# A change to a kernel

A Trainium2 kernel in raw Bass. Each change is traced through the code before it is run; then its result is given, and at the end why.

## The inputs

From the reference program:

~~~python
D_MODEL = 2048
BATCH = 1
SEQ = 512
DEPTH = 1
SGU_WIDTH = D_MODEL
SGU_GROUPS = 8
SGU_GROUP_DIM = SGU_WIDTH // SGU_GROUPS
SGU_CHUNK = 128
GLA_HEADS = 4
GLA_KEY_WIDTH = D_MODEL // 2
GLA_VALUE_WIDTH = D_MODEL
GLA_HEAD_K = GLA_KEY_WIDTH // GLA_HEADS
GLA_HEAD_V = GLA_VALUE_WIDTH // GLA_HEADS
GLA_GATE_RANK = 16
GLA_GATE_TEMP = 16.0
GLA_CHUNK = 64
PEER_HEADS = 8
PEER_N_KEYS = 128
PEER_N_EXPERTS = PEER_N_KEYS * PEER_N_KEYS
PEER_QUERY_DIM = 256
PEER_HALF = PEER_QUERY_DIM // 2
PEER_TOPK = 16
PEER_TOKEN_BLOCK = 64
EPS = 1e-6
IN_SPLIT_SIZES = (SGU_WIDTH, SGU_WIDTH,
                  GLA_KEY_WIDTH, GLA_KEY_WIDTH,
                  GLA_VALUE_WIDTH, GLA_VALUE_WIDTH,
                  GLA_GATE_RANK,
                  D_MODEL, D_MODEL)
IN_WIDTH = sum(IN_SPLIT_SIZES)
kernel_name = "hybrid_sgu_gla_peer_block"
_drawn_inputs = setup_inputs
def setup_inputs(seed: int = 0) -> dict:
    key = jax.random.key(seed)
    ks = jax.random.split(key, 20)
    f32 = jnp.float32
    L, D = DEPTH, D_MODEL
    def nrm(k, shape, scale):
        return jax.random.normal(k, shape, f32) * scale
    return {
        "x": jax.random.normal(ks[0], (BATCH, SEQ, D), f32),
        "g_mix": 1.0 + nrm(ks[1], (L, D), 0.02),
        "w_in": nrm(ks[2], (L, D, IN_WIDTH), D ** -0.5),
        "w_s": nrm(ks[3], (L, SGU_GROUPS, SGU_CHUNK, SGU_CHUNK), SGU_CHUNK ** -0.5),
        "b_s": 1.0 + nrm(ks[4], (L, SGU_GROUPS, SGU_CHUNK), 0.02),
        "ln_v_g": 1.0 + nrm(ks[5], (L, SGU_WIDTH), 0.02),
        "ln_v_b": nrm(ks[6], (L, SGU_WIDTH), 0.02),
        "w_alpha_up": nrm(ks[7], (L, GLA_GATE_RANK, GLA_KEY_WIDTH), GLA_GATE_RANK ** -0.5),
        "b_alpha": nrm(ks[8], (L, GLA_KEY_WIDTH), 0.02),
        "gla_norm_g": 1.0 + nrm(ks[9], (L, GLA_HEAD_V), 0.02),
        "w_branch_a": nrm(ks[10], (L, SGU_WIDTH, D), SGU_WIDTH ** -0.5),
        "w_branch_b": nrm(ks[11], (L, GLA_VALUE_WIDTH, D), GLA_VALUE_WIDTH ** -0.5),
        "w_out": nrm(ks[12], (L, D, D), D ** -0.5),
        "g_ffn": 1.0 + nrm(ks[13], (L, D), 0.02),
        "w_query": nrm(ks[14], (L, D, PEER_HEADS * PEER_QUERY_DIM), D ** -0.5),
        "sub_keys": nrm(ks[15], (L, PEER_HEADS, 2, PEER_N_KEYS, PEER_HALF), PEER_HALF ** -0.5),
        "expert_u": nrm(ks[16], (L, PEER_N_EXPERTS, D), D ** -0.5),
        "expert_v": nrm(ks[17], (L, PEER_N_EXPERTS, D), D ** -0.5),
        "g_final": 1.0 + nrm(ks[18], (D,), 0.02),
    }
def setup_inputs(seed=0):
    import zlib
    import numpy as np
    out = dict(_drawn_inputs(seed))
    spreads = {}
    factors = {'g_mix': 3.481,
     'b_s': 8.0,
     'ln_v_g': 8.0,
     'ln_v_b': 8.0,
     'b_alpha': 8.0,
     'gla_norm_g': 8.0,
     'g_ffn': 8.0,
     'w_query': 6.018,
     'sub_keys': 6.024,
     'expert_u': 6.629,
     'expert_v': 5.993,
     'g_final': 2.841}
    for name, (base, spread) in spreads.items():
        noise = np.random.default_rng([zlib.crc32(name.encode()), seed]).standard_normal(out[name].shape)
        drawn = base * np.exp(spread * noise) if base else spread * noise
        out[name] = __import__('jax').numpy.asarray(drawn.astype(out[name].dtype))
    for name, factor in factors.items():
        out[name] = (out[name] * factor).astype(out[name].dtype)
    return out
~~~

## The kernel

This version passes the check below. Parts that the changes do not touch are left out, as marked.

~~~python
from contextlib import ExitStack, contextmanager
import concourse.bass as bass
from concourse import mybir
F32 = mybir.dt.float32
F32R = mybir.dt.float32r
U32 = mybir.dt.uint32
BF16 = mybir.dt.bfloat16
ALU = mybir.AluOpType
ACT = mybir.ActivationFunctionType
AX_X = mybir.AxisListType.X
P = 128
T = 512
D = 2048
TT = T // P
KT = D // P
BW = 512
NB = D // BW
# ... lines 18 to 22 left out
GROUPS = 8
RANK = 16
STACK = 80
PH = 8
KEYS = 128
TOPK = 16
# ... lines 29 to 33 left out
WTOK = 4
STAGE_TOK = 32
DENSE_T = 3
DENSE = DENSE_T * P
SLOTS = PH * TOPK
ROW_BUFS = 4
VALUE_BUFS = 8
EXTRA = 32
COLS = DENSE - EXTRA
STAGES = COLS // STAGE_TOK
# ... lines 44 to 49 stand in the diff
N_CONST = 7
EXTRA_SLOTS = P // EXTRA
EXTRA_ROWS = SLOTS // EXTRA_SLOTS
# ... lines 53 to 59 left out
class Count:
    def __init__(self, start=0):
        self.base, self.k, self.total = start, 0, 0
    def next(self, by=1):
        self.k += by
        self.total += by
        return self.base + self.k
    def now(self, off=0):
        return self.base + (self.k + off)
def positions():
    unit, acc, evac, found = 0, 0, [1] * 4, {}
# ... lines 71 to 80 left out
        unit, acc, evac = unit + units, acc + accs, [e + r for e, r in zip(evac, reads)]
# ... lines 82 to 85 left out
def repeat(eng, n, *counts):
    with eng.Fori(0, n) as i:
        starts = [(c.base, c.k, c.total) for c, _ in counts]
        for c, per in counts:
            c.base, c.k = i * per + (c.base + c.k), 0
        yield i
        for (c, per), (_, _, total) in zip(counts, starts):
            assert c.total - total == per, (c.total - total, per)
    for (c, per), (base, k, total) in zip(counts, starts):
        c.base, c.k, c.total = base + (k + n * per), 0, total + n * per
# ... lines 96 to 121 left out
def program(nc, x, x_t, weights, g_mix, g_ffn, g_final, w_s_t, b_s, ln_g, ln_b, w_up, b_alpha, norm_g,
            keys_t, g_ffn_row, expert_u, expert_v, out):
    with ExitStack() as ctx:
        place = [nc.sbuf_base + 511 & ~511]
# ... lines 126 to 132 left out
        x_high = at("x_high", [P, TT, KT, P], F32R, region_x)
        x_low = at("x_low", [P, TT, KT, P], F32R, region_x + 32 * 1024)
        raw = at("raw", [P, 2, D], F32, room(16))
        high = at("high", [P, 2, D], F32R, room(16))
        low = at("low", [P, 2, D], F32R, room(16))
# ... lines 138 to 153 left out
                t = at(name, shape, dtype, self.at)
                self.at += n + 31 & ~31
                assert self.at <= self.limit, (name, self.at, self.limit)
                return t
        c = Region(small, region_c)
        ident = c("ident", [P, P])
        iota = c("iota", [P, KEYS])
        iota16 = c("iota16", [P, TOPK])
        gmix = c("gmix", [P, KT])
        gffn = c("gffn", [P, KT])
        normg = c("normg", [P, DV // P])
        balpha = c("balpha", [P, HEADS * DT])
        squares = c("squares", [P, 2, TT])
        squares_sum = c("squares_sum", [P, TT])
# ... lines 168 to 223 left out
        x_pack = at("x_pack", [P, KT, DENSE], F32R, region_a)
        low_pack = at("low_pack", [P, KT, DENSE], F32R, region_x)
# ... lines 226 to 229 left out
        masked = c("masked", [P, TT, KEYS])
        top_v = c("top_v", [P, TT, 2, TOPK])
        top_i = c("top_i", [P, TT, 2, TOPK], U32)
        cand = c("cand", [P, TT, TOPK * TOPK])
        best = c("best", [P, TT, TOPK])
        pos = c("pos", [P, TT, TOPK], U32)
        peer_sum = c("peer_sum", [P, 2, TT * PH])
        assert c.at <= region_c + 17 * 1024
        skeys_at = region_c + 17 * 1024
# ... lines 239 to 245 stand in the diff
        c = Region(region_b, region_b + 24 * 1024)
        pos_half = c("pos_half", [P, 2, TT, P], U32)
        extra_slots = at("extra_slots", [P, SLOTS], U32, region_b)
        extra_gates = at("extra_gates", [P, SLOTS], F32, region_b + 1024)
        picked = at("picked", [P, P, TOPK], F32, region_b)
        c.at = region_b + 8 * 1024
        pos_f = c("pos_f", [P, 2, TT, P])
        expert_i = c("expert_i", [P, 2, TT, P])
        onehot16 = c("onehot16", [P, P, TOPK])
        c = Region(region_c, skeys_at)
        idx1_t = c("idx1_t", [P, DENSE])
        idx2_t = c("idx2_t", [P, DENSE])
        gate_high = c("gate_high", [P, DENSE], F32R)
        gate_low = c("gate_low", [P, DENSE])
        hit1 = c("hit1", [P, WTOK, P])
        hit2 = [c(f"hit2{n}", [P, WTOK, P], F32R) for n in range(2)]
        rows = [at("rows0", [P, WTOK, 2, P], F32R, c.at), at("rows1", [P, WTOK, 2, P], F32R, skeys_at + 3 * 1024)]
# ... lines 263 to 268 left out
        act_in = at("act_in", [P, 2, EG, COLS], F32, region_b)
        gates_in = at("gates_in", [P, 2, STAGES, EG, STAGE_TOK], F32, region_b + 12 * 1024)
        a_high = [at(f"a_high{g}", [P, EG, COLS], F32R, region_c + g * 12 * 1024) for g in range(2)]
        a_low = [at(f"a_low{g}", [P, EG, COLS], F32R, region_c + g * 12 * 1024 + 6 * 1024) for g in range(2)]
# ... lines 273 to 275 left out
        last_rows = [xb[:, t, :] for t in range(DENSE_T)]
        last_rows.append(at("last_sparse", [P, D], F32, region_x + 56 * 1024)[:])
        values = at("values", [P, KT, DENSE], F32, region_x + 32 * 1024)
        sums = [at(f"sums{t}", [P, D], F32, region_x + 8 * t * 1024) for t in range(DENSE_T)]
        sums.append(at(f"sums{DENSE_T}", [P, D], F32, region_a + 24 * 1024))
        extra_sum = at("extra_sum", [P, D], F32, region_a + 16 * 1024)
        junk = [at(f"junk{t}", [P, D], F32, where) for t, where in enumerate((
            region_x + 24 * 1024, region_c + 32 * 1024, region_c + 24 * 1024, region_a + 8 * 1024))]
        bank = [ctx.enter_context(nc.psum_tensor(f"bank{b}", [P, BW], F32)) for b in range(2)]
        twin = ctx.enter_context(nc.psum_tensor("twin", [P, 2 * BW], F32))
# ... lines 286 to 291 stand in the diff
        extra_i_dram = nc.dram_tensor("extra_i_dram", (EXTRA_SLOTS, EXTRA, EXTRA_ROWS), U32).ap()
        extra_gate_dram = nc.dram_tensor("extra_gate_dram", (EXTRA_SLOTS, EXTRA, EXTRA_ROWS), F32).ap()
        act_dram = nc.dram_tensor("act_dram", (ETILES, P, COLS), F32).ap()
        retrieved_dram = nc.dram_tensor("retrieved_dram", (ETILES // EG, P, STAGES, EG * STAGE_TOK), F32).ap()
        def sem(name):
            return ctx.enter_context(nc.semaphore(name))
# ... lines 298 to 302 left out
        unit_done = sem("unit_done")
        acc_done = sem("acc_done")
        evac = [sem(f"evac{b}") for b in range(4)]
# ... lines 306 to 407 left out
        def _(sp):
# ... lines 409 to 423 left out
            for n in range(RING_FROM, N_UNITS):
                place, before = raw_place(n), max((m for m in range(n - 4, n) if raw_place(m) == raw_place(n)),
                                                  default=None)
                if place == 3 and before is None:
                    sp.wait_ge(stage_out[1], 16 * PIECES * (STAGES // 2))
                elif place == 2 and before is None:
                    sp.wait_ge(unit_done, FIRST_UNIT + LEAD)
                else:
                    sp.wait_ge(low_done, before + 1)
                sp.dma_start(raws[place], weights[n]).then_inc(raw_in[place], 16)
            for n, t in enumerate((DENSE_T, *range(DENSE_T))):
                for half in range(NB // 2):
                    cols = slice((NB // 2 + half) * BW, (NB // 2 + half + 1) * BW)
                    sp.wait_ge(normed, TT * NB + n * (NB // 2) + half + 1)
                    sp.dma_start(out[t * P:(t + 1) * P, cols], last_rows[t][:, cols]).then_inc(out_done, 16)
        @block.gpsimd
        def _(pool):
            step = Count()
            def then(ins):
                ins.then_inc(pool_step, 1)
                pool.wait_ge(pool_step, step.next())
            nc.gpsimd.iota(iota[:], pattern=[[1, KEYS]], base=0, channel_multiplier=0,
                           allow_small_or_imprecise_dtypes=True)
            nc.gpsimd.iota(iota16[:], pattern=[[1, TOPK]], base=0, channel_multiplier=0,
                           allow_small_or_imprecise_dtypes=True)
            then(nc.gpsimd.memset(ident[:], 0.0))
            nc.gpsimd.affine_select(out=ident[:], in_=ident[:], compare_op=ALU.not_equal, fill=1.0, base=0,
                                    pattern=[[-1, P]], channel_multiplier=1).then_inc(const_made, 1)
            then(nc.gpsimd.memset(scan_keep[:], 1.0))
            nc.gpsimd.memset(scan_keep[:].rearrange("p (n c) -> p n c", c=CHUNK)[:, :, 0:1], 0.0)
            then(nc.gpsimd.memset(att_keep[:], 1.0))
            then(nc.gpsimd.affine_select(out=att_keep[:], in_=att_keep[:], compare_op=ALU.is_ge, fill=0.0,
                                         base=0, pattern=[[1, P]], channel_multiplier=-1))
            unit = Count()
            def low_part(slot, place=None):
                pool.wait_ge(high_done, unit.next())
                rounded = raw[:, slot, :] if place is None else raws[place]
                nc.gpsimd.tensor_tensor(low[:, slot, :], rounded, high[:, slot, :].bitcast(F32),
                                        ALU.subtract).then_inc(low_done, 1)
            unit.next()
            for piece in range(4):
                cols = slice(piece * BW, (piece + 1) * BW)
# ... lines 466 to 469 left out
                nc.gpsimd.tensor_tensor(low[:, 0, cols], raw[:, 0, cols], high[:, 0, cols].bitcast(F32),
# ... lines 471 to 475 left out
            nc.gpsimd.affine_select(out=ws[:], in_=ws[:], compare_op=ALU.is_ge, fill=0.0, base=0,
                                    pattern=[[0, GROUPS], [1, P]],
                                    channel_multiplier=-1).then_inc(const_made, 1)
# ... lines 479 to 505 left out
            def fetch_v(n):
# ... lines 507 to 511 left out
                else:
                    pool.wait_ge(unit_done, AT["values"]["unit"])
# ... lines 514 to 541 left out
        def _(act):
# ... lines 543 to 546 left out
            def then(ins):
                ins.then_inc(act_step, 1)
                act.wait_ge(act_step, step.next())
            def high_part(first=False):
                nonlocal slot
                n = unit.next()
                if not first:
                    act.wait_ge(unit_done, n - 2)
                act.wait_ge(raw_in[slot], slot_in[slot].next(16))
                nc.scalar.activation(high[:, slot, :], raw[:, slot, :], ACT.Copy).then_inc(high_done, 1)
                slot ^= 1
            ring_unit = RING_FROM
            def ring_high():
                nonlocal slot, ring_unit
                place = raw_place(ring_unit)
                ring_unit += 1
                act.wait_ge(unit_done, unit.next() - 2)
                act.wait_ge(raw_in[place], slot_in[place].next(16))
                nc.scalar.activation(high[:, slot, :], raws[place], ACT.Copy).then_inc(high_done, 1)
# ... lines 566 to 573 left out
            def high_of(k, tiles):
                nc.scalar.activation(x_high[:, :, k, :], tiles, ACT.Copy).then_inc(xh_done, 1)
# ... lines 576 to 588 left out
            def first_high_part(piece):
                cols = slice(piece * BW, (piece + 1) * BW)
# ... lines 591 to 612 left out
            def v_block(nb):
                for t in range(TT):
                    if t < TT - 1:
                        act.wait_ge(acc_done, acc.next())
                    else:
                        act.wait_ge(unit_done, done.now())
# ... lines 619 to 635 left out
            for t in range(TT):
                if t < TT - 1:
                    act.wait_ge(acc_done, acc.next())
                else:
                    act.wait_ge(unit_done, done.now())
# ... lines 641 to 668 left out
            for kg in range(4):
                done.next()
                if kg < 3:
                    high_part()
                    act.wait_ge(unit_done, done.now())
# ... lines 674 to 684 left out
            def gate_unit(j, index, first):
                high_part()
                act.wait_ge(unit_done, done.next())
# ... lines 688 to 704 left out
            def u_unit(j, first):
                high_part()
                act.wait_ge(unit_done, done.next())
# ... lines 708 to 716 left out
            act.wait_ge(unit_done, AT["attention"]["unit"])
# ... lines 718 to 721 left out
            heads, silu_used, tiles, stages = Count(), Count(-2), Count(), Count()
            def attention_head(h, last=False):
# ... lines 724 to 751 left out
                for t in range(TT):
                    if t < TT - 1:
                        act.wait_ge(acc_done, acc.next())
                    else:
                        act.wait_ge(unit_done, now)
# ... lines 757 to 771 left out
                def o_tile(t):
                    o = bank[5 - t % 2]
                    act.wait_ge(o_mm, tiles.next())
# ... lines 775 to 777 left out
                    act.wait_ge(o_done, tiles.now())
# ... lines 779 to 788 left out
                def silu(t):
                    if t < TT - 1:
                        act.wait_ge(acc_done, acc.next())
                    else:
                        act.wait_ge(unit_done, now)
# ... lines 794 to 882 left out
            def query_head(first):
                for p in range(2):
                    act.wait_ge(unit_done, done.next())
# ... lines 886 to 892 left out
            def pack(tile, source, *ks):
                for k in ks:
                    nc.scalar.activation(tile[:, k, :].rearrange("p (t c) -> p t c", c=P),
                                         source[:, 0:DENSE_T, k, :].bitcast(F32), ACT.Copy).then_inc(x_packed, 1)
# ... lines 897 to 914 left out
            def expert_unit(j, index, first=False, high=high_part):
                high()
                act.wait_ge(unit_done, done.next())
                if not first:
                    act.wait_ge(act_stored[j], stored[j].now())
                nc.scalar.activation(act_out[:, j, 0:COLS], bank[j][:, 0:COLS], ACT.Gelu).then_inc(evac[j], 1)
                act.wait_ge(evac[j], read[j].next())
                stored[j].next(16)
                dst = act_dram[index] if isinstance(index, int) else act_dram[
                    bass.ds(index, 1)].rearrange("a p n -> (a p) n")
                act.dma_start(dst, act_out[:, j, 0:COLS]).then_inc(act_stored[j], 16)
# ... lines 926 to 928 left out
            def gate_parts(which, token):
                act.wait_ge(hits_made, made.next())
                for n in range(WTOK):
# ... lines 932 to 935 left out
            def pairs(n, index):
                with repeat(act, n, *experts(2)) as i:
                    for j in range(2):
# ... lines 939 to 950 stand in the diff
            act.wait_ge(extra_named, 1)
            for dram, tile in ((extra_i_dram, extra_slots), (extra_gate_dram, extra_gates)):
                act.dma_start(dram.rearrange("j i g -> i j g"),
                              tile[P - EXTRA:P, :].rearrange("p (j g) -> p j g", j=EXTRA_SLOTS)).then_inc(extra_saved, 16)
            act.wait_ge(slots_turned, 1)
            for src, dst in ((4, idx1_t), (5, idx2_t), (6, gate_high)):
                ins = nc.scalar.activation(dst[:], bank[src][:, 0:DENSE], ACT.Copy)
            ins.then_inc(slots_kept, 1)
            for n in range(TURN):
                expert_unit(n % 2, LEAD + n, high=ring_high)
            kept_stages = [Count(), Count()]
            def keep_stage(s, half, n):
# ... lines 963 to 965 left out
                firsts = slice(n * P // PIECES, (n + 1) * P // PIECES)
                groups = slice(n * P // PIECES // EG, (n + 1) * P // PIECES // EG)
# ... lines 968 to 1003 left out
            for n in range(TRAIL):
# ... lines 1005 to 1017 left out
                if n == TRAIL - 7:
                    act.dma_start(sums[DENSE_T][:], xa_dram[DENSE_T]).then_inc(sums_in, 16)
# ... lines 1020 to 1056 left out
            def last_root(n, t):
                act.wait_ge(ms_done, 3 + n)
                act.wait_ge(sq_done, 2 * TT + (2 if n == 0 else 2 + DENSE_T + n))
# ... lines 1060 to 1066 left out
            def store_first(n, t):
                for db in range(NB // 2):
                    act.wait_ge(scaled, n * (NB // 2) + db + 1)
                    cols = slice(db * BW, (db + 1) * BW)
                    act.dma_start(out[t * P:(t + 1) * P, cols], last_rows[t][:, cols]).then_inc(out_done, 16)
# ... lines 1072 to 1083 left out
            for db in (NB - 2, NB - 1):
                for t in range(DENSE_T):
                    act.wait_ge(summed, DENSE_T * db + t + 1)
# ... lines 1087 to 1096 left out
        def _(dve):
            step = Count()
            turns, xh = Count(), Count()
            def then(ins):
                ins.then_inc(dve_step, 1)
                dve.wait_ge(dve_step, step.next())
# ... lines 1103 to 1105 left out
            def scaled_blocks(t, *blocks):
                for b in blocks:
                    cols = slice(b * BW, (b + 1) * BW)
                    nc.vector.tensor_scalar(xb[:, t, cols], xa[:, t, cols], norm_inv[:, t:t + 1], None,
                                            ALU.mult).then_inc(normed, 1)
# ... lines 1111 to 1116 left out
            def low_turned(gain, late_blocks=False):
                for k in range(KT):
# ... lines 1119 to 1121 left out
                    dve.wait_ge(xh_done, xh.next())
                    nc.vector.scalar_tensor_tensor(
                        out=x_low[:, :, k, :], in0=by_tile(bank[4 + k % 4][:]), scalar=gain(k),
                        in1=x_high[:, :, k, :].bitcast(F32), op0=ALU.mult, op1=ALU.subtract).then_inc(xl_done, 1)
            def low_of(k, tiles):
                dve.wait_ge(xh_done, xh.next())
# ... lines 1128 to 1131 left out
            def low_input(*ks):
                for k in ks:
                    dve.wait_ge(xh_done, xh.next())
                    nc.vector.scalar_tensor_tensor(
                        out=x_low[:, :, k, :], in0=by_tile(xt[:, k, :]), scalar=gmix[:, k:k + 1],
                        in1=x_high[:, :, k, :].bitcast(F32), op0=ALU.mult, op1=ALU.subtract).then_inc(xl_done, 1)
# ... lines 1138 to 1144 left out
            for g in range(4):
                quarter = xt[:, 4 * g:4 * g + 4, :]
                nc.vector.tensor_tensor(quarter, quarter, inv_row.unsqueeze(1).to_broadcast([P, 4, T]),
                                        ALU.mult).then_inc(xt_scaled, 1)
# ... lines 1149 to 1180 left out
            with repeat(dve, GROUPS, (mixes, 2), (products, 2), (read[0], 1), (read[1], 1), (step, 3)) as g:
# ... lines 1182 to 1187 left out
                for j in range(2):
# ... lines 1189 to 1194 left out
                    nc.vector.tensor_tensor(
                        xa[:, :, bass.ds(g * (2 * P) + j * P, P)],
                        sgu_sum[:].rearrange("p (t c) -> p t c", c=P),
                        sgu_act[:, j, :].rearrange("p (t c) -> p t c", c=P), ALU.mult).then_inc(sgu_done, 1)
# ... lines 1199 to 1207 left out
            tiles = Count()
# ... lines 1209 to 1211 left out
            def attention_head(h, last=False):
# ... lines 1213 to 1238 left out
                for dt in range(DT):
                    dve.wait_ge(unit_done, done.next())
                    read[dt].next()
                    nc.vector.tensor_tensor(k_inv[:, dt, :], bank[dt][:], k_inv[:, dt, :],
                                            ALU.mult).then_inc(evac[dt], 1)
# ... lines 1244 to 1249 left out
                for dt in range(DT):
                    dve.wait_ge(unit_done, done.next())
                    read[2 + dt].next()
                    nc.vector.scalar_tensor_tensor(out=q_dec[:, dt, :], in0=bank[2 + dt][:], scalar=float(DK) ** -0.5,
                                                   in1=q_dec[:, dt, :], op0=ALU.mult,
                                                   op1=ALU.mult).then_inc(evac[2 + dt], 1)
# ... lines 1256 to 1278 left out
                dve.wait_ge(o_done, tiles.now(TT))
# ... lines 1280 to 1283 left out
                for t in range(TT):
# ... lines 1285 to 1289 left out
                    nc.vector.scalar_tensor_tensor(out=where, in0=where, scalar=head_inv[:, t:t + 1],
                                                   in1=silu_out[:, t % 2, :], op0=ALU.mult,
                                                   op1=ALU.mult).then_inc(y_done, 1)
# ... lines 1293 to 1298 left out
            with repeat(dve, KT // 2, (done, 2), (loads[0], 16), (loads[1], 16)) as i:
                for j in range(2):
                    dve.wait_ge(unit_done, done.next())
                    dve.wait_ge(gate_loaded[j], loads[j].next(16))
                    nc.vector.tensor_tensor(merged[:, bass.ds(i * 2 + j, 1), :].rearrange("p a t -> p (a t)"),
                                            bank[j][:], gate_in[:, j, :], ALU.mult).then_inc(evac[j], 1)
# ... lines 1305 to 1307 left out
            def merge_attention(j, k):
                dve.wait_ge(unit_done, done.next())
                dve.wait_ge(gate_loaded[j], loads[j].next(16))
                nc.vector.tensor_tensor(gate_mul[:], bank[j][:], gate_in[:, j, :], ALU.mult).then_inc(evac[j], 1)
# ... lines 1312 to 1329 left out
            def residual(nb, t):
                if t < TT - 1:
                    dve.wait_ge(acc_done, acc.next())
                else:
                    dve.wait_ge(unit_done, done.next(4))
# ... lines 1335 to 1340 left out
            nc.vector.tensor_scalar(norm_ms[:], squares[:, 0, :], 1.0 / D, EPS, ALU.mult, ALU.add).then_inc(ms_done, 1)
# ... lines 1342 to 1370 left out
            with repeat(dve, PH, (scans, 2), (step, 13)) as h:
                for p in range(2):
# ... lines 1373 to 1375 left out
                    nc.vector.tensor_copy(
                        all_i[:, :, p, bass.ds(h, 1), :].rearrange("p t a k -> p t (a k)"),
                        top_i[:, :, p, :]).then_inc(topped, 1)
                for t in range(TT):
                    ins = nc.vector.tensor_tensor(
                        cand[:, t, :].rearrange("p (a b) -> p a b", b=TOPK),
                        top_v[:, t, 0, :].unsqueeze(2).to_broadcast([P, TOPK, TOPK]),
                        top_v[:, t, 1, :].unsqueeze(1).to_broadcast([P, TOPK, TOPK]), ALU.add)
                then(ins)
                then(top16(lambda t: cand[:, t, :], lambda t: cand_masked[:, t, :],
# ... lines 1386 to 1391 stand in the diff
            then(nc.vector.tensor_copy(peer_sum[:, 1, :], best_v[:, :, 0]))
            nc.vector.tensor_tensor(best_v, best_v,
                                    peer_sum[:, 0, :].unsqueeze(2).to_broadcast([P, TT * PH, TOPK]),
                                    ALU.subtract).then_inc(peer_diff, 1)
            dve.wait_ge(extra_x_saved, 16)
            pos_v = all_pos[:].rearrange("p t h k -> p t (h k)")
            nc.vector.tensor_single_scalar(pos_half[:, 0, :, :], pos_v, 4, ALU.logical_shift_right)
            then(nc.vector.tensor_single_scalar(pos_half[:, 1, :, :], pos_v, TOPK - 1, ALU.bitwise_and))
# ... lines 1400 to 1406 stand in the diff
                        picked[:].rearrange("p (h k) a -> p h k a", k=TOPK),
                        onehot16[:].rearrange("p (h k) a -> p h k a", k=TOPK),
                        all_i[:, t, p, :, :].unsqueeze(2).to_broadcast([P, PH, TOPK, TOPK]), ALU.mult))
                    then(nc.vector.tensor_reduce(expert_i[:, p, t, :], picked[:], AX_X, ALU.add))
            dve.wait_ge(peer_exp, 1)
            then(nc.vector.tensor_reduce(peer_sum[:, 0, :], best_v, AX_X, ALU.add))
            then(nc.vector.reciprocal(peer_sum[:, 1, :], peer_sum[:, 0, :]))
            nc.vector.tensor_tensor(best_v, best_v,
                                    peer_sum[:, 1, :].unsqueeze(2).to_broadcast([P, TT * PH, TOPK]),
                                    ALU.mult).then_inc(slots_done, 1)
            dve.wait_ge(slots_done, 1)
            nc.vector.memset(extra_pick[:], 0.0)
            nc.vector.tensor_copy(extra_gates[:], all_best[:, DENSE_T - 1, :, :].rearrange("p h k -> p (h k)"))
            nc.vector.scalar_tensor_tensor(out=extra_slots[:], in0=expert_i[:, 0, DENSE_T - 1, :], scalar=float(KEYS),
                                           in1=expert_i[:, 1, DENSE_T - 1, :], op0=ALU.mult,
# ... lines 1422 to 1424 left out
            nc.vector.tensor_tensor(wide_extra[:], wide_extra[:], gffn_all[:], ALU.mult)
            dve.wait_ge(slots_kept, 1)
            then(nc.vector.tensor_tensor(gate_low[:], bank[6][:, 0:DENSE], gate_high[:].bitcast(F32), ALU.subtract))
            nc.vector.tensor_tensor(wide[:], xb[:, DENSE_T, :], gffn_all[:], ALU.mult)
            nc.vector.tensor_copy(slot_gate[:], all_best[:, DENSE_T, :, :].rearrange("p h k -> p (h k)"))
            then(nc.vector.scalar_tensor_tensor(out=slot_i[:], in0=expert_i[:, 0, DENSE_T, :], scalar=float(KEYS),
                                                in1=expert_i[:, 1, DENSE_T, :], op0=ALU.mult, op1=ALU.add))
            dve.sem_inc(listed_done, 1)
            picks = extra_pick[:, P - EXTRA:P]
            then(nc.vector.tensor_copy(picks, ident[:, 0:EXTRA]))
            for j in range(1, EXTRA_SLOTS):
                then(nc.vector.tensor_tensor(picks, picks, ident[:, j * EXTRA:(j + 1) * EXTRA], ALU.add))
# ... lines 1437 to 1443 stand in the diff
                if step > 0:
                    dve.wait_ge(rows_done, step)
                nc.vector.tensor_tensor(hit1[:], keys, by_key(idx1_t, token), ALU.is_equal)
                nc.vector.tensor_tensor(hit2[step % 2][:], keys, by_key(idx2_t, token),
                                        ALU.is_equal).then_inc(hits_made, 1)
            def gate_sum(step):
                s, token = step // STEPS, step % STEPS * WTOK
# ... lines 1451 to 1454 left out
                nc.vector.tensor_reduce(stage[half][:, :, token:token + WTOK].rearrange("p i t -> p t i"), parts, AX_X,
# ... lines 1456 to 1472 left out
            def weighted(n):
# ... lines 1474 to 1477 left out
                if n == first:
                    nc.vector.tensor_scalar(wide[:], where[:], w, None, ALU.mult).then_inc(rows_used, 1)
# ... lines 1480 to 1504 left out
            def product(slot):
# ... lines 1506 to 1508 left out
                nc.vector.tensor_tensor(acts, acts, gates, ALU.mult).then_inc(product_done, 1)
# ... lines 1510 to 1520 left out
            def gained(t, db):
                cols = slice(db * BW, (db + 1) * BW)
                nc.vector.tensor_tensor(last_rows[t][:, cols], sums[t][:, cols], gfin[:, cols], ALU.mult)
            def last_scale(n, t):
# ... lines 1525 to 1527 left out
                for db in range(NB // 2, NB):
                    cols = slice(db * BW, (db + 1) * BW)
                    nc.vector.scalar_tensor_tensor(out=last_rows[t][:, cols], in0=sums[t][:, cols], scalar=norm_inv[:, t:t + 1],
                                                   in1=gfin[:, cols], op0=ALU.mult, op1=ALU.mult).then_inc(normed, 1)
            def added_again(db, t):
                place, cols = DENSE_T * db + t, slice(db * BW, (db + 1) * BW)
                dve.wait_ge(turned_back, place + 1)
                nc.vector.tensor_tensor(sums[t][:, cols], bank[4 + place % 4][:], sums[t][:, cols],
                                        ALU.add).then_inc(summed, 1)
            def gained_again(db):
                for t in range(DENSE_T):
                    dve.wait_ge(summed, DENSE_T * db + t + 1)
# ... lines 1540 to 1543 left out
            for n in range(ETILES):
                slot, db, group = n // EG % 2, n % EG, n // EG
                for dd in range(NB):
                    if dd < NB - 1:
                        dve.wait_ge(acc_done, acc.next())
                    else:
                        dve.wait_ge(unit_done, done.next())
                    where = values[:, NB * db + dd, 0:COLS]
                    if group == 0:
                        nc.vector.tensor_copy(where, bank[dd][:, 0:COLS]).then_inc(evac[dd], 1)
                    else:
                        nc.vector.tensor_tensor(where, bank[dd][:, 0:COLS], where, ALU.add).then_inc(evac[dd], 1)
# ... lines 1556 to 1567 left out
                while added < sums_by(n + 1):
# ... lines 1569 to 1573 left out
                    if added == V_ROWS:
                        dve.wait_ge(rows_used, U_ROWS + V_ROWS)
                        dve.wait_ge(sums_in, 16)
                        nc.vector.tensor_tensor(sums[DENSE_T][:], wide[:], sums[DENSE_T][:],
                                                ALU.add).then_inc(sparse_done, 1)
                if n == ETILES - 5:
                    dve.wait_ge(gfin_in, 16)
                    first_sum(0, DENSE_T)
                    for part in range(NB // 2):
                        gained(DENSE_T, part)
                if n == ETILES - NB:
                    dve.wait_ge(again_in, 16 * DENSE_T)
                    dve.wait_ge(extra_placed, 1)
                    nc.vector.tensor_tensor(sums[DENSE_T - 1][:], wide[:], sums[DENSE_T - 1][:],
                                            ALU.add).then_inc(extra_added, 1)
                    dve.wait_ge(extra_added, 1)
                if n == ETILES - 3:
                    last_scale(0, DENSE_T)
            for t in range(DENSE_T):
                added_again(NB - 1, t)
                first_sum(t + 1, t)
            for t in range(DENSE_T):
                last_scale(t + 1, t)
        @block.tensor
        def _(pe):
            unit, slot = Count(), 0
            free = [Count() for _ in range(4)]
# ... lines 1601 to 1607 stand in the diff
                for k in range(KT):
# ... lines 1609 to 1624 stand in the diff
                nonlocal slot
                weights_ready()
                n = 0
                for t in range(TT):
                    if kg == 0:
                        pe.wait_ge(evac[t], free[t].next())
                    for kk in range(4):
# ... lines 1632 to 1634 left out
                        w = slice(kk * BW, (kk + 1) * BW)
                        for left, right, first, last in ((x_high, high, k == 0, False), (x_high, low, False, False),
                                                         (x_low, high, False, k == KT - 1)):
# ... lines 1638 to 1641 left out
                            if kk == 3 and t == TT - 1 and left is x_low:
                                ins.then_inc(unit_done, 1)
# ... lines 1644 to 1649 left out
            def turned_column(b, base, normed_before=None):
# ... lines 1651 to 1668 left out
                pe.wait_ge(evac[b], free[b].next())
                for k in range(KT):
                    pe.wait_ge(xl_done, base + k + 1)
# ... lines 1672 to 1681 left out
                ins.then_inc(unit_done, 1)
                slot ^= 1
            def first_unit():
                nonlocal slot
                unit.next()
                for k in range(4):
# ... lines 1688 to 1693 left out
                    for t in range(TT):
                        if k == 0:
                            pe.wait_ge(evac[t], free[t].next())
# ... lines 1697 to 1699 left out
                ins.then_inc(unit_done, 1)
# ... lines 1701 to 1717 left out
            column(0, tile_waits=1)
# ... lines 1719 to 1739 left out
            pe.wait_ge(evac[2], free[2].next())
# ... lines 1741 to 1745 left out
            ins.then_inc(unit_done, 1)
# ... lines 1747 to 1811 left out
            column_pair = [(unit, 2), (free[0], 1), (free[1], 1)]
            column(0, tile_waits=2)
# ... lines 1814 to 1827 left out
            with repeat(pe, NB - 1, (unit, 4), *banks(1)):
# ... lines 1829 to 1831 left out
            def query_head(h, first):
                if first:
                    turned_column(0, 5 * KT, normed_before=0)
                else:
                    column(0)
                column(1)
                if first:
                    pe.wait_ge(keys_in, 16)
                for p in range(2):
                    pe.wait_ge(evac[p], free[p].now(1))
# ... lines 1842 to 1847 left out
                                               start=True, stop=True)
                    ins.then_inc(scored, 1)
            query_head(0, True)
# ... lines 1851 to 1860 stand in the diff
                             (6, all_best[:].rearrange("p t h k -> p t (h k)"))):
                for t in range(DENSE_T):
                    ins = nc.tensor.transpose(bank[b][:, t * P:(t + 1) * P], slots[:, t, :], ident[:])
            ins.then_inc(slots_turned, 1)
            for n in range(TURN):
                column(n % 2, cols=COLS)
            made, outs = Count(), Count()
            def gate_step(which, first=False):
# ... lines 1869 to 1871 left out
                for token in range(WTOK):
                    ins = nc.tensor.matmul(twin[:, token * 2 * P:(token + 1) * 2 * P], hit2[which][:, token, :],
                                           rows[which][:, token, :, :], start=True, stop=True)
                ins.then_inc(step_mm, 1)
            def gate_pair(first=False):
                column(0, cols=COLS)
                gate_step(0, first)
                column(1, cols=COLS)
                gate_step(1)
            gate_pair(first=True)
            with repeat(pe, STAGES * STEPS // 2 - 1, *column_pair, (made, 2), (outs, 2)):
# ... lines 1883 to 1887 left out
            def value_unit(g, between=lambda dd: None):
                nonlocal slot
                weights_ready()
                for dd in range(NB):
                    pe.wait_ge(evac[dd], free[dd].next())
# ... lines 1893 to 1899 left out
                    ins.then_inc(acc_done if dd < NB - 1 else unit_done, 1)
# ... lines 1901 to 1906 left out
            def turn_back(db, dd, newer=0):
                pe.wait_ge(evac[dd], free[dd].now(1 - newer))
                for t in range(DENSE_T):
                    place = DENSE_T * db + t
                    if dd == 0 and place >= 4:
                        pe.wait_ge(summed, place - 3)
# ... lines 1913 to 1999 left out
    ins = {name: nc.dram_tensor(name, value.shape, mybir.dt.from_np(value.dtype), kind="ExternalInput").ap()
           for name, value in arrays.items()}
# ... lines 2002 to 2005 left out
~~~

## The check

Each version is built for the chip and then run in the instruction-level simulator with its race detector on. The run must end, and the outputs must be finite and agree with the reference within bounds. A version can fail by a data race, a semaphore race, a deadlock, NaN or inf, wrong values, a read of memory that it has not written, or a refusal by the build. The simulator fills memory that was never written with NaN and refuses most reads of bytes that still belong to an earlier tile.

## Change 1, to the kernel above

~~~diff
--- before.py
+++ after.py
@@ -44,6 +44,7 @@
 STEPS = STAGE_TOK // WTOK
 LEAD = 16
 TURN = 2
+PACKED = 6
 FIRST_STEP = LEAD + TURN
 TRAIL = ETILES - FIRST_STEP - STEPS * STAGES
 PIECES = 4
@@ -239,7 +240,6 @@
         c = Region(skeys_at, region_c + 40 * 1024)
         skeys = c("skeys", [P, 2 * PH, KEYS])
         cand_masked = c("cand_masked", [P, TT, TOPK * TOPK])
-        all_i = c("all_i", [P, TT, 2, PH, TOPK])
         all_best = c("all_best", [P, TT, PH, TOPK])
         all_pos = c("all_pos", [P, TT, PH, TOPK], U32)
         act_out = at("act_out", [P, 2, DENSE], F32, skeys_at)
@@ -286,6 +286,9 @@
         bank += [twin[:, b * BW:(b + 1) * BW] for b in range(2)]
         wide = ctx.enter_context(nc.psum_tensor("wide", [P, 4 * BW], F32))
         bank += [wide[:, b * BW:(b + 1) * BW] for b in range(4)]
+        all_i = twin[:].rearrange("p (t a h k) -> p t a h k", t=TT, a=2, h=PH)
+        key_numbers = bank[0][:, DENSE:DENSE + KEYS]
+        place_numbers = bank[1][:, DENSE:DENSE + TOPK]
         gates_dram = nc.dram_tensor("gates_dram", (2 * KT, P, T), F32).ap()
         xa_dram = nc.dram_tensor("xa_dram", (TT, P, D), F32).ap()
         extra_x_dram = nc.dram_tensor("extra_x_dram", (EXTRA_SLOTS, EXTRA, D), F32).ap()
@@ -939,12 +942,15 @@
                         expert_unit(j, index + (i * 2 + j))
             for j in range(2):
                 expert_unit(j, j, True)
+                pack(low_pack, x_low, *range(4 * j, 4 * j + 4))
             act.dma_start(gffn_all[:], g_ffn_row.partition_broadcast(P)).then_inc(gffn_in, 16)
             act.wait_ge(extra_x_saved, 16)
             act.dma_start(wide_extra[:], extra_x_dram.rearrange("j i d -> (j i) d")).then_inc(extra_x_in, 16)
-            for n in range(4):
-                expert_unit(n % 2, 2 + n)
+            for n in range(2, 4):
+                expert_unit(n % 2, n)
                 pack(low_pack, x_low, *range(4 * n, 4 * n + 4))
+            for j in range(2):
+                expert_unit(j, 4 + j)
             act.wait_ge(peer_diff, 1)
             nc.scalar.activation(all_best[:], all_best[:], ACT.Exp).then_inc(peer_exp, 1)
             pairs((LEAD - 6) // 2, 6)
@@ -1386,6 +1392,8 @@
                            lambda t: best[:, t, :], lambda t: pos[:, t, :]))
                 nc.vector.tensor_copy(all_best[:, :, bass.ds(h, 1), :].rearrange("p t a k -> p t (a k)"), best[:])
                 nc.vector.tensor_copy(all_pos[:, :, bass.ds(h, 1), :].rearrange("p t a k -> p t (a k)"), pos[:])
+            nc.vector.tensor_copy(key_numbers, iota[:])
+            nc.vector.tensor_copy(place_numbers, iota16[:])
             then(nc.vector.memset(peer_sum[:], 0.0))
             best_v = all_best[:].rearrange("p t h k -> p (t h) k")
             nc.vector.tensor_copy(peer_sum[:, 0, :], best_v[:, :, 0])
@@ -1400,7 +1408,7 @@
             then(nc.vector.tensor_copy(pos_f[:], pos_half[:]))
             for t in range(TT):
                 for p in range(2):
-                    then(nc.vector.tensor_tensor(onehot16[:], iota16[:].unsqueeze(1).to_broadcast([P, P, TOPK]),
+                    then(nc.vector.tensor_tensor(onehot16[:], place_numbers.unsqueeze(1).to_broadcast([P, P, TOPK]),
                                                  pos_f[:, p, t, :].unsqueeze(2).to_broadcast([P, P, TOPK]),
                                                  ALU.is_equal))
                     then(nc.vector.tensor_tensor(
@@ -1437,7 +1445,7 @@
             taken = Count()
             def by_key(tile, token):
                 return tile[:, token:token + WTOK].unsqueeze(2).to_broadcast([P, WTOK, P])
-            keys = iota[:].unsqueeze(1).to_broadcast([P, WTOK, P])
+            keys = key_numbers.unsqueeze(1).to_broadcast([P, WTOK, P])
             parts = twin[:].rearrange("p (t h i) -> p t i h", h=2, i=P)
             def gate_hits(step):
                 token = step * WTOK
@@ -1601,7 +1609,7 @@
             filled = Count()
             def weights_ready():
                 pe.wait_ge(low_done, unit.next())
-            def column(b, tile_waits=None, tiles=TT, freeing=False, cols=None):
+            def column(b, tile_waits=None, freeing=False, cols=None):
                 nonlocal slot
                 weights_ready()
                 pe.wait_ge(evac[b], free[b].next())
@@ -1609,16 +1617,28 @@
                     if tile_waits is not None:
                         pe.wait_ge(xl_done, tile_waits * KT + k + 1)
                     w = slice(k * P, (k + 1) * P)
-                    o, xh, xl = bank[b][:, 0:tiles * P], x_high[:, 0:tiles, k, :], x_low[:, 0:tiles, k, :]
+                    o, xh, xl = bank[b][:], x_high[:, :, k, :], x_low[:, :, k, :]
                     if cols is not None:
-                        o, xh = bank[b][:, 0:cols], x_pack[:, k, 0:cols]
-                        if cols == COLS:
-                            xl = low_pack[:, k, 0:cols]
+                        o, xh, xl = bank[b][:, 0:cols], x_pack[:, k, 0:cols], low_pack[:, k, 0:cols]
                     nc.tensor.matmul(o, high[:, slot, w], xh, start=(k == 0), stop=False)
                     nc.tensor.matmul(o, high[:, slot, w], xl, start=False, stop=False)
                     ins = nc.tensor.matmul(o, low[:, slot, w], xh, start=False, stop=(k == KT - 1))
                     if freeing and k < KT - 1:
                         ins.then_inc(x_free, 1)
+                ins.then_inc(unit_done, 1)
+                slot ^= 1
+            def unpacked_column(b):
+                nonlocal slot
+                weights_ready()
+                pe.wait_ge(evac[b], free[b].next())
+                for k in range(KT):
+                    w = slice(k * P, (k + 1) * P)
+                    nc.tensor.matmul(bank[b][:, 0:DENSE], high[:, slot, w], x_low[:, 0:DENSE_T, k, :], start=(k == 0),
+                                     stop=False)
+                    nc.tensor.matmul(bank[b][:, 0:COLS], high[:, slot, w], x_pack[:, k, 0:COLS], start=False,
+                                     stop=False)
+                    ins = nc.tensor.matmul(bank[b][:, 0:COLS], low[:, slot, w], x_pack[:, k, 0:COLS], start=False,
+                                           stop=(k == KT - 1))
                 ins.then_inc(unit_done, 1)
                 slot ^= 1
             def block_unit(kg, refill=None, pause=lambda n: None):
@@ -1851,10 +1871,13 @@
             with repeat(pe, PH - 1, *column_pair, (scans, 2)) as h:
                 query_head(h + 1, False)
             pe.wait_ge(x_packed, KT)
-            with repeat(pe, LEAD // 2, *column_pair):
-                column(0, tiles=DENSE_T, cols=DENSE)
-                column(1, tiles=DENSE_T, cols=DENSE)
+            with repeat(pe, PACKED // 2, *column_pair):
+                unpacked_column(0)
+                unpacked_column(1)
             pe.wait_ge(x_packed, 2 * KT)
+            with repeat(pe, (LEAD - PACKED) // 2, *column_pair):
+                column(0, cols=COLS)
+                column(1, cols=COLS)
             pe.wait_ge(scores_done, 2 * PH)
             pe.wait_ge(slots_done, 1)
             for b, slots in ((4, expert_i[:, 0, :, :]), (5, expert_i[:, 1, :, :]),
~~~

### Trace

1. The hunks, in order.
- `PACKED = 6`: a new constant.
- `all_i` leaves SBUF, so `all_best` and `all_pos` move down 4096 bytes.
- `all_i` becomes a view of PSUM `twin` (banks 2 and 3). `key_numbers` is `bank[0][:, 384:512]` and `place_numbers` is `bank[1][:, 384:400]`.
- ScalarE: the four `pack(low_pack, ...)` groups move from after expert units 2 to 5 to after units 0 to 3.
- VectorE: two new copies fill `key_numbers` and `place_numbers`; `onehot16` and `keys` read them.
- TensorE: `column` loses `tiles`; `unpacked_column` is new; the 16 lead units split into 6 unpacked and 10 packed around `pe.wait_ge(x_packed, 2 * KT)`.

2. Shapes. `twin` has 1024 fp32 columns and 4·2·8·16 = 1024; tile t lies in bank 2 + t // 2. 384 + 128 = 512 fits bank 0.

3. Operand rules. The Trainium skill, "PSUM — Partial Sum Buffer", states that VectorE writes to PSUM need a 4-byte dtype and that one instruction takes at most one PSUM tensor input. The three new destinations are F32. The `is_equal` into `onehot16` has `place_numbers` (PSUM) and `pos_f` (SBUF). The product into `picked` has `onehot16` (SBUF) and `all_i` (PSUM). `hit1` and `hit2` have `keys` (PSUM) with `idx1_t` or `idx2_t` (SBUF). Each has one PSUM input. The per-head copy into `all_i[:, :, p, ds(h, 1), :]` spans both banks of `twin` at a loop-held offset; the `wide[:]` writes span four banks as one tensor, and the page allows 4-byte writes at such an offset.

4. Counts. Units: 6 + 10 = 16 = `LEAD`, and `column_pair` advances `unit` by 2 and `free[0]`, `free[1]` by 1 a trip, 3 + 5 trips. ScalarE still runs units 0 to 5, then `pairs(5, 6)`. `x_packed` rises from 16 to 32 through four groups of 4, as before.

5. Deadlock at `x_packed >= 32`? TensorE now waits there before unit 6. The last pack group follows `expert_unit(1, 3)`, which needs only `unit_done` of unit 3 and the wait on `extra_x_saved` ahead of it. That semaphore's increment is left out; VectorE waits on it after `peer_diff` and before anything tied to unit 6. All 16 packs are issued before `act.wait_ge(peer_diff, 1)`, so the printed lines show no cycle.

6. Does `low_pack` overwrite live data? It takes `region_x` bytes 0 to 24 KiB (16·384·4 = 24576), inside `x_high`; `x_low` starts at 32 KiB. `unpacked_column` reads `x_low` and `x_pack` only. The first pack follows `act.wait_ge(unit_done, ...)` of expert unit 0, a matmul behind every query-head matmul that read `x_high`, and behind `x_packed >= KT`, which covers ScalarE's own reads of `x_high`. That wait closes it.

7. Accumulation in `unpacked_column`. At k = 0 the `start=True` matmul writes columns 0:384; the next two add on 0:352, whose bits it set. For k = 1 to 15 all three add. The sum on 0:352 is high·x_low + high·x_pack + low·x_pack, the same three terms as before, and ScalarE reads only `0:COLS`. The values are right.

8. Are columns 384 onward preserved? A starting matmul clears bits, not data, and the expert units write at most 0:384. `query_head` uses `column(0)` and `column(1)` over all 512 columns, but the copies follow the head loop, whose scans follow the last scores (the scan wait is left out). `iota` and `iota16` are written at the start by GpSimd. `keys` is last read in `gate_hits`; the data survive until then.

9. `all_i` in banks 2 and 3. It is written per head and last read in the `picked` product, before `slots_done`. `gate_step` writes `twin` after `pe.wait_ge(slots_done, 1)`, which closes that side. The bank that the score matmuls target is left out, so no finding rests on it. The move of `all_best` and `all_pos` brings them to `skeys_at` + 12 KiB and + 14 KiB, above `act_out` (3 KiB); the lines for neighbours such as `stage` are left out.

10. Who else is in banks 0 and 1 when VectorE touches them? The same page of the skill states that two of TensorE, ScalarE and VectorE on one bank and quadrant at once raise a collision with wrong or dropped data, even on disjoint columns and even read against read, and that guards must go by bank, not by address. All these accesses cover 128 partitions, so all four quadrants.

11. The new copies. `nc.vector.tensor_copy(key_numbers, iota[:])` writes bank 0 after head 7's top-16 work. No wait precedes it on `unit_done`, no printed one on `evac[0]`, and it increments nothing. TensorE leaves the head loop, passes `pe.wait_ge(x_packed, KT)` and runs `unpacked_column(0)`: 48 matmuls into `bank[0][:, 0:384]`, guarded by `low_done` and `evac[0]` only. `evac[0]` is incremented here by ScalarE's `Gelu`, which reads `bank[0][:, 0:352]`. The first VectorE signal after the copies is `peer_diff`; ScalarE waits on it only after unit 5, and TensorE never directly. So the matmuls and the `Gelu` reads of units 0, 2 and 4 are unordered with the bank 0 copy, and units 1, 3 and 5 with the bank 1 copy.

12. The `place_numbers` reads. Eight `is_equal` trips (t = 0, p = 0 through t = 3, p = 1) read `bank[1][:, 384:400]` after `peer_diff` and before `slots_done`. TensorE waits for `slots_done` only after unit 15. Units 7, 9, 11, 13 and 15 write bank 1 with no edge to any of the eight reads.

13. The `keys` reads. `STAGES` = 352 / 32 = 11 and `STEPS` = 8 give 88 steps. `gate_hits(step)` waits only on `rows_done >= step` and reads bank 0 twice. `gate_pair` runs `column(0)`, `gate_step(0)`, `column(1)`, `gate_step(1)`. In `gate_pair`, hits of step 0 are needed only by `gate_step(0)`, which comes after that pair's `column(0)`; so `column(0)`, writing `bank[0][:, 0:352]`, does not wait for them. The same holds for step 44 and step 86. ScalarE's `Gelu` on bank 0 interleaves likewise.

14. Weighing. The arithmetic, counts and operand rules hold on the printed lines, and no byte is shared, so a detector that compares addresses alone would stay quiet. The check counts a PSUM bank conflict as a race, and steps 11 to 13 show VectorE sharing banks 0 and 1 with TensorE and ScalarE without ordering, on every schedule and over more than a hundred instructions. The first met is the copy into `key_numbers` against the lead units in bank 0. The forecast is a bank conflict.

Verdict before the run: it fails with a data race (chance of passing: 17 in 100).

### Result

The version failed with a data race.

~~~text
PsumBankConflict: PSUM bank conflict (core 0): DVE WRITE(bank0) and the earlier PE WRITE(bank0) both use PSUM bank 0, partitions 0-31, and nothing orders them: the earlier instruction is PE instruction #9053 and engine DVE is only synchronized with PE instructions through #8909.
Prior Instruction I-12953 :  PE Matmult out=[dt.float32@bank0_set:[[512, 128], [1, 352]]] in=[dt.float32r@x_pack_116_set+5760:[[6144, 128], [1, 352]], dt.float32r@low_53_set+3968:[[4096, 128], [1, 128]]] start_tensor_calc=False stop_tensor_calc=True tile_size=(128, 128) tile_position=(0, 0)  update:S[unit_done]++1
Current Instruction I-7033 : DVE TensorCopy out=[dt.float32@bank0_set+384:[[512, 128], [1, 128]]] in=[dt.float32@iota_59_set:[[128, 128], [1, 128]]] 
~~~

## Trying a fix

Step 11 found this: DVE I-7033 copies `iota` to bank 0 at +384, unordered after PE I-12953, #9053, with DVE synchronized through #8909. Steps 12 and 13 name the later reads. Every use must leave banks 0 and 1; `iota` and `iota16` in SBUF already hold both tables.

~~~diff
--- before.py
+++ after.py
@@ -288,6 +288,4 @@
         bank += [wide[:, b * BW:(b + 1) * BW] for b in range(4)]
         all_i = twin[:].rearrange("p (t a h k) -> p t a h k", t=TT, a=2, h=PH)
-        key_numbers = bank[0][:, DENSE:DENSE + KEYS]
-        place_numbers = bank[1][:, DENSE:DENSE + TOPK]
         gates_dram = nc.dram_tensor("gates_dram", (2 * KT, P, T), F32).ap()
         xa_dram = nc.dram_tensor("xa_dram", (TT, P, D), F32).ap()
@@ -1393,6 +1391,4 @@
                 nc.vector.tensor_copy(all_best[:, :, bass.ds(h, 1), :].rearrange("p t a k -> p t (a k)"), best[:])
                 nc.vector.tensor_copy(all_pos[:, :, bass.ds(h, 1), :].rearrange("p t a k -> p t (a k)"), pos[:])
-            nc.vector.tensor_copy(key_numbers, iota[:])
-            nc.vector.tensor_copy(place_numbers, iota16[:])
             then(nc.vector.memset(peer_sum[:], 0.0))
             best_v = all_best[:].rearrange("p t h k -> p (t h) k")
@@ -1409,5 +1405,5 @@
             for t in range(TT):
                 for p in range(2):
-                    then(nc.vector.tensor_tensor(onehot16[:], place_numbers.unsqueeze(1).to_broadcast([P, P, TOPK]),
+                    then(nc.vector.tensor_tensor(onehot16[:], iota16[:].unsqueeze(1).to_broadcast([P, P, TOPK]),
                                                  pos_f[:, p, t, :].unsqueeze(2).to_broadcast([P, P, TOPK]),
                                                  ALU.is_equal))
@@ -1446,5 +1442,5 @@
             def by_key(tile, token):
                 return tile[:, token:token + WTOK].unsqueeze(2).to_broadcast([P, WTOK, P])
-            keys = key_numbers.unsqueeze(1).to_broadcast([P, WTOK, P])
+            keys = iota[:].unsqueeze(1).to_broadcast([P, WTOK, P])
             parts = twin[:].rearrange("p (t h i) -> p t i h", h=2, i=P)
             def gate_hits(step):
~~~

The copies are gone and every later table read now stays in SBUF, so VectorE no longer enters banks 0 and 1 there. Counts and sizes do not move, and `all_i` in `twin`, the earlier packs and the 6 + 10 split stay. The remaining risk is a second fault hidden behind the first: a left-out user of `twin`, such as the score matmuls, or of the SBUF bytes that `all_best` and `all_pos` now take. Likely neither conflicts, so a pass is favoured. Chance of passing: 82 in 100.

The patched version passed the check.

The pass confirms that, with both tables read from SBUF, no bank conflict is left in the simulator; the patched version was not run on a chip. It cures the fault and adds no order. It gives up the PSUM tables and keeps `all_i` in `twin`. "Every use must leave banks 0 and 1" is too strong: semaphore waits could also have ordered the uses. No run tested the `onehot16` and `keys` hunks alone.

## Why change 1 failed

The rule comes from the Trainium skill, "PSUM — Partial Sum Buffer": two engines on one bank and quadrant collide even on disjoint columns. A chip would be harmed whenever they overlap in time: status 1004, and the VectorE write mostly dropped. Before the change, `unit_done` and `evac[0]` ordered `column` with ScalarE's `Gelu`, and no printed VectorE line touched bank 0 in this phase.

The trace in hindsight. Steps 10 and 11 decided it and named the reported copy.

Step 5 is false in "needs only `unit_done` of unit 3 and the wait on `extra_x_saved`": `expert_unit` also waits on `raw_in`, `act_stored[j]` and `evac[j]`. Step 6 is false in "reads `x_low` and `x_pack` only": it also reads `high` and `low`. Step 11 is false in "The first VectorE signal after the copies is `peer_diff`": two `then(...)` calls raise `dve_step` before it, and only VectorE is seen to wait on that. Step 11 is also false in "No wait precedes it on `unit_done`": VectorE waits on `unit_done` in earlier phases, as in the loop that writes `merged`, but no printed wait covers the lead units. No conclusion changes.

Steps 5, 8, 9 and 13 rested partly on left-out lines. The patched version lacks the reads of steps 12 and 13, which no run reached. It leaves `all_i` in `twin`, `unpacked_column` and the early packs as the change made them, so its pass bears out the conclusions of steps 4 to 7 and 9, and step 3 for `all_i` alone, for the simulator only. The first result bears out step 14: between two engines in PSUM, the detector compares banks and quadrants, not bytes.

To carry over. When a change parks data in spare columns of a PSUM bank that matmuls still write, check every new read and write of it for a semaphore order against each other engine using that bank and quadrant. Disjoint columns give no protection.
